# A change to a kernel

A Trainium2 kernel in raw Bass. Each change is traced through the code before it is run; then its result is given, and at the end why.

## The inputs

From the reference program:

~~~python
D_MODEL = 2048
BATCH = 1
SEQ = 512
DEPTH = 1
HEAD_DIM = 128
MIX_WIDTH = D_MODEL
N_RET_HEADS = MIX_WIDTH // HEAD_DIM // 2
N_DIFF_HEADS = MIX_WIDTH // HEAD_DIM // 2
RET_DK = HEAD_DIM
RET_DV = HEAD_DIM
RET_WIDTH = N_RET_HEADS * RET_DV
DIFF_DQK = HEAD_DIM // 2
DIFF_DV = HEAD_DIM
DIFF_WIDTH = N_DIFF_HEADS * DIFF_DV
D_FF = 4 * D_MODEL
RET_CHUNK = 128
Q_BLOCK = 128
ROPE_THETA = 500000.0
RET_THETA = 10000.0
DIFF_ROT_DIM = DIFF_DQK // 4
NORM_EPS = 1e-6
GN_EPS = 1e-5
IN_SPLITS = (RET_WIDTH, RET_WIDTH, RET_WIDTH, RET_WIDTH,
             N_DIFF_HEADS * 2 * DIFF_DQK, N_DIFF_HEADS * 2 * DIFF_DQK, DIFF_WIDTH)
IN_WIDTH = sum(IN_SPLITS)
kernel_name = "hybrid_retention_diffattn_block"
_drawn_inputs = setup_inputs
def setup_inputs(seed: int = 0) -> dict:
    key = jax.random.key(seed)
    ks = jax.random.split(key, 18)
    f32 = jnp.float32
    x = jax.random.normal(ks[0], (BATCH, SEQ, D_MODEL), f32)
    c = jax.random.normal(ks[1], (BATCH, D_MODEL), f32)
    w_ada = jax.random.normal(ks[2], (DEPTH, D_MODEL, 6 * D_MODEL), f32) * (0.5 * D_MODEL ** -0.5)
    b_ada = jax.random.normal(ks[3], (DEPTH, 6 * D_MODEL), f32) * 0.02
    norm1_w = 1.0 + 0.05 * jax.random.normal(ks[4], (DEPTH, D_MODEL), f32)
    norm2_w = 1.0 + 0.05 * jax.random.normal(ks[5], (DEPTH, D_MODEL), f32)
    w_in = jax.random.normal(ks[6], (DEPTH, D_MODEL, IN_WIDTH), f32) * D_MODEL ** -0.5
    ret_gn_w = 1.0 + 0.05 * jax.random.normal(ks[7], (DEPTH, RET_WIDTH), f32)
    diff_lq1 = 0.1 * jax.random.normal(ks[8], (DEPTH, DIFF_DQK), f32)
    diff_lk1 = 0.1 * jax.random.normal(ks[9], (DEPTH, DIFF_DQK), f32)
    diff_lq2 = 0.1 * jax.random.normal(ks[10], (DEPTH, DIFF_DQK), f32)
    diff_lk2 = 0.1 * jax.random.normal(ks[11], (DEPTH, DIFF_DQK), f32)
    diff_subln_w = 1.0 + 0.05 * jax.random.normal(ks[12], (DEPTH, DIFF_WIDTH), f32)
    w_out = jax.random.normal(ks[13], (DEPTH, MIX_WIDTH, D_MODEL), f32) * MIX_WIDTH ** -0.5
    w_mlp1 = jax.random.normal(ks[14], (DEPTH, D_MODEL, D_FF), f32) * D_MODEL ** -0.5
    w_mlp2 = jax.random.normal(ks[15], (DEPTH, D_FF, D_MODEL), f32) * D_FF ** -0.5
    final_norm_w = 1.0 + 0.05 * jax.random.normal(ks[16], (D_MODEL,), f32)
    return {"x": x, "c": c, "w_ada": w_ada, "b_ada": b_ada, "norm1_w": norm1_w,
            "norm2_w": norm2_w, "w_in": w_in, "ret_gn_w": ret_gn_w,
            "diff_lq1": diff_lq1, "diff_lk1": diff_lk1, "diff_lq2": diff_lq2,
            "diff_lk2": diff_lk2, "diff_subln_w": diff_subln_w, "w_out": w_out,
            "w_mlp1": w_mlp1, "w_mlp2": w_mlp2, "final_norm_w": final_norm_w}
def setup_inputs(seed=0):
    import zlib
    import numpy as np
    out = dict(_drawn_inputs(seed))
    spreads = {}
    factors = {'norm1_w': 3.733,
     'ret_gn_w': 8.0,
     'diff_lq1': 5.977,
     'diff_lk1': 64.0,
     'diff_lq2': 64.0,
     'diff_subln_w': 32.2,
     'norm2_w': 8.0,
     'diff_lk2': 8.0}
    for name, (base, spread) in spreads.items():
        noise = np.random.default_rng([zlib.crc32(name.encode()), seed]).standard_normal(out[name].shape)
        drawn = base * np.exp(spread * noise) if base else spread * noise
        out[name] = __import__('jax').numpy.asarray(drawn.astype(out[name].dtype))
    for name, factor in factors.items():
        out[name] = (out[name] * factor).astype(out[name].dtype)
    return out
~~~

## The kernel

This version passes the check below. Parts that the changes do not touch are left out, as marked.

~~~python
from contextlib import ExitStack
import numpy as np
import concourse.bass as bass
from concourse import mybir
F32 = mybir.dt.float32
F32R = mybir.dt.float32r
BF16 = mybir.dt.bfloat16
ALU = mybir.AluOpType
ACT = mybir.ActivationFunctionType
AX_X = mybir.AxisListType.X
P128 = 128
D = 2048
TOK = 512
KT = D // P128
TB = TOK // P128
# ... lines 16 to 20 left out
HALF = D // 2
NORM_EPS = 1e-6
# ... lines 23 to 29 left out
BLOCKS = 8
CHUNK = BLOCKS * P128
NRAW = 4
NW = 2
NADA = 4
NADA_1 = 6
MLP_GROUPS = FF // P128 // BLOCKS
EARLY = 4
FIRST = KT
C_DIF = FIRST + 6 * EARLY + 8 * (NRET - 1 - EARLY)
C_OUT = C_DIF + 6 * NDIF
C_MLP = C_OUT + 2 * KT
PER_GROUP = 4 * BLOCKS
# ... lines 43 to 49 stand in the diff
def norm_columns(n):
    return slice(NORM_BLOCKS[n - 1][0], NORM_BLOCKS[n - 1][-1] + 1)
def half_tokens(part):
    return slice(part * TOK // 2, (part + 1) * TOK // 2)
def squares(m):
    return m + (1 if m >= 2 * KT else 0)
def ada_phase(h):
    if not isinstance(h, int):
# ... lines 58 to 68 left out
GROUP_OF = {k: g for g, ks in enumerate(K_GROUPS) for k in ks}
# ... lines 70 to 72 left out
STRIP = [0, 512, 896, 1152]
STRIPS = 1280
ROWS = [0, 128, 384, 768]
V_B1, V_B, V_N1, V_N2, V_FIN, V_HEAD = 0, 32, 96, 112, 128, 144
N_VEC = 160
class Count:
    def __init__(self, base, *terms):
        self.base, self.terms = base, terms
    def __add__(self, n):
        return Count(self.base + n, *self.terms)
    def value(self, per=1, add=0):
        total = self.base // per + add
        for factor, register in self.terms:
            assert factor % per == 0
            total = (factor // per) * register + total
        return total
    def place(self, ring):
        assert all(factor % ring == 0 for factor, _ in self.terms)
        return self.base % ring
    def above(self, n):
        return bool(self.terms) or self.base >= n
# ... lines 94 to 109 left out
def block_kernel(nc, x_t, c, ada, weights, vecs, lams, rot, decay, ident_in, mask_in, out):
    with ExitStack() as ctx:
        def sb(name, shape, dt=F32):
            return ctx.enter_context(nc.sbuf_tensor(name, shape, dt))
        def sem(name):
            return ctx.enter_context(nc.semaphore(name))
# ... lines 116 to 122 left out
        rows_out = sb("rows_out", [P128, TB, D])
        xy = sb("xy", [P128, KT, TOK])
        vec = sb("vec", [P128, N_VEC])
# ... lines 126 to 128 left out
        inv_d = sb("inv_d", [P128, 1])
        ident = ident_r[:].bitcast(F32)
# ... lines 131 to 133 left out
        modr = sb("modr", [P128, 4, KT])
# ... lines 135 to 139 left out
        tok_v = sb("tok_v", [P128, TB])
        tok_r = sb("tok_r", [P128, TB])
# ... lines 142 to 152 left out
        pair, row = [P128, 2, TOK], [P128, TOK]
        sq, sq_head, ve = in_turn([("sq", pair, F32)], [("sq_head", row, F32), ("ve", row, F32)])
        hf, o_sb, sq_hi = in_turn([("hf", pair, F32)], [("o_sb", row, F32), ("sq_hi", row, F32R)])
        rot_a, rot_b = sb("rot_a", row), sb("rot_b", row)
        ssq, rs0 = in_turn([("ssq", row, F32)], [("rs0", row, F32)])
        r_all, rs1 = in_turn([("r_all", row, F32)], [("rs1", row, F32)])
        sq_lo = sb("sq_lo", row, F32R)
        ssq, rs0, r_all, rs1 = ssq[:], rs0[:], r_all[:], rs1[:]
# ... lines 161 to 165 left out
        def sbh(name, shape, dt=F32):
            return heads.enter_context(nc.sbuf_tensor(name, shape, dt))
# ... lines 168 to 197 left out
        u_hi = sb("u_hi", [P128, BLOCKS, TOK], F32R)
        u_lo = sb("u_lo", [P128, BLOCKS, TOK], F32R)
        relu = sb("relu", [P128, 2, TOK])
        usq = sb("usq", [P128, 2, TOK])
        bank = [ctx.enter_context(nc.psum_tensor(f"bank{i}", [P128, TOK], F32)) for i in range(8)]
        ps_a, ps_b, ps_c, ps_d = bank[4:8]
# ... lines 204 to 209 left out
        hi_ready, lo_ready, chunk_done = sem("hi_ready"), sem("lo_ready"), sem("chunk_done")
# ... lines 211 to 215 left out
        sq_ready, ssq_ready = sem("sq_ready"), sem("ssq_ready")
        mean_done, tok_v_ready, tok_r_ready = sem("mean_done"), sem("tok_v_ready"), sem("tok_r_ready")
# ... lines 218 to 232 left out
        y_part_ready, y_dif_ready, root_gated = sem("y_part_ready"), sem("y_dif_ready"), sem("root_gated")
        top_ready, ntop_ready, prob_ready = sem("top_ready"), sem("ntop_ready"), sem("prob_ready")
        top2_ready, ntop2_ready, prob2_ready = sem("top2_ready"), sem("ntop2_ready"), sem("prob2_ready")
        rtotal_ready, r_first_ready = sem("rtotal_ready"), sem("r_first_ready")
        second_ready, diff_ready, diff_turned = sem("second_ready"), sem("diff_ready"), sem("diff_turned")
        bank_free = [sem(f"bank_free{i}") for i in range(4)]
        relu_ready, u_hi_ready, usq_ready, u_ready = sem("relu_ready"), sem("u_hi_ready"), sem("usq_ready"), sem("u_ready")
# ... lines 240 to 245 stand in the diff
        @block.sync
        def _(sp):
            def load_raw(s):
                r = s.place(NRAW)
                before = s + -NRAW
                if not s.terms and before.base in WHOLE:
                    sp.wait_ge(chunk_done, before.base + 1)
                elif s.above(NRAW):
                    sp.wait_ge(lo_ready, made(before))
                sp.dma_start(raw[:, r], weights[s.value()]).then_inc(raw_landed[r], 16)
            def load_ada(a):
                r = ada_place(a)[0]
                ring = NADA if a.above(A_RET) else NADA_1
                if a.above(ring):
                    sp.wait_ge(dot_done, a.value(1, 1 - ring))
                sp.dma_start(ada_at(r), ada[a.value()]).then_inc(ada_landed[r], 16)
            def load_phase(h, s0, slots):
                part = 0
                for j in range(len(slots)):
                    load_raw(s0 + (j + 2))
# ... lines 266 to 268 left out
                    if j == 2 and (not isinstance(h, int) or h < NRET):
                        sp.wait_ge(strips_ready, h)
                        sp.dma_start(decay_sb[:], decay[h]).then_inc(decay_landed, 16)
            sp.dma_start(silu_c[:], c.partition_broadcast(P128)).then_inc(c_landed, 16)
            for p in range(KT // 2):
                sp.dma_start(xy[:, 2 * p:2 * p + 2], x_t[:, 2 * p:2 * p + 2]).then_inc(x_landed[p], 16)
# ... lines 275 to 283 left out
            with sp.Fori(EARLY + 1, NRET) as h:
                load_phase(h, Count(C_DIF - 8 * NRET, (8, h)), ADA_8)
            sp.wait_ge(k_ready, NRET)
            sp.dma_start(rot_sb[:, 0], rot[1, 0]).then_inc(rot_landed, 16)
            sp.dma_start(rot_sb[:, 1], rot[1, 1]).then_inc(rot_landed, 16)
            load_phase(NRET, Count(C_DIF), ADA_LAST)
            with sp.Fori(0, 10) as i:
                for j in range(4):
                    load_raw(Count(C_DIF + 8 + j, (4, i)))
            for s in range(C_OUT, C_MLP):
                if C_OUT + 4 <= s < C_OUT + 12:
                    p = s - C_OUT - 4
                    sp.wait_ge(act_ready, KT + 2 * p + 2)
                    sp.dma_start(xy[:, 2 * p:2 * p + 2], x_t[:, 2 * p:2 * p + 2]).then_inc(x_landed[p], 16)
                load_raw(Count(s))
                m = (s - C_OUT - 4) // 2
                if s % 2 == C_OUT % 2 and 4 <= m < 12:
                    for a in range(4):
                        load_ada(Count(A_RET + 2 * C_GATE2 + 4 * (m - 4) + a))
            with sp.Fori(0, (N_CHUNKS - C_MLP) // 4) as i:
# ... lines 304 to 313 stand in the diff
        def _(pe):
            def split_products(pairs, s, done=chunk_done):
                w = w_place(s)
                pe.wait_ge(hi_ready, made(s))
                for i, acc, hi, lo, first, _, ready in pairs:
                    if ready is not None:
                        pe.wait_ge(*ready)
                    stationary = w_hi[:, w, i * P128:(i + 1) * P128]
                    pe.matmul(acc, stationary, hi, start=first, stop=False)
                    pe.matmul(acc, stationary, lo, start=False, stop=False)
                pe.wait_ge(lo_ready, made(s))
                for i, acc, hi, _, _, last, _ in pairs:
                    mm = pe.matmul(acc, w_lo[:, w, i * P128:(i + 1) * P128], hi, start=False, stop=last)
                if done is not None:
                    mm.then_inc(done, 1)
            def tile_chunk(s, b, half):
                split_products([(i, bank[b][:], act_hi[:, 8 * half + i], act_lo[:, 8 * half + i],
                                 half == 0 and i == 0, half == 1 and i == BLOCKS - 1, None)
                                for i in range(BLOCKS)], s)
            def first_chunk(k):
                split_products([(i, bank[i][:], act_hi[:, k], act_lo[:, k], k == 0, k == KT - 1,
                                 (act_ready, SPLIT.index(k) + 1) if i == 0 else None) for i in range(BLOCKS)], Count(k))
            def whole_chunk(k):
                pe.wait_ge(raw_landed[k % NRAW], 16 * (k // NRAW + 1))
                pe.wait_ge(h_ready, WHOLE.index(k) + 1)
                for i in range(BLOCKS):
                    mm = pe.matmul(bank[i][:], raw[:, k % NRAW, i * P128:(i + 1) * P128], xy[:, k],
                                   start=k == 0, stop=k == KT - 1)
                mm.then_inc(chunk_done, 1)
            def quad_chunk(s, j, ready0):
                split_products([(i, bank[i % 4][:], act_hi[:, 2 * j + i // 4], act_lo[:, 2 * j + i // 4],
                                 j == 0 and i < 4, j == 7 and i >= 4,
                                 (act_ready, ready0 + 2 * j + i // 4 + 1) if i % 4 == 0 else None)
                                for i in range(BLOCKS)], s)
            def tile_part(s, b, half, part, done):
                cols = half_tokens(part)
                split_products([(i, bank[b][:, cols], act_hi[:, 8 * half + i, cols], act_lo[:, 8 * half + i, cols],
                                 half == 0 and i == 0, half == 1 and i == BLOCKS - 1, None)
                                for i in range(BLOCKS)], s, done)
            def quad_part(s, j, part, between, done):
                cols, w = half_tokens(part), w_place(s)
                hi_count, lo_count = (0, 0) if part == 0 else (2 * KT, 2 * KT)
                pe.wait_ge(hi_ready, made(s))
                for k in (2 * j, 2 * j + 1):
                    pe.wait_ge(act_hi_half_ready if part == 0 else act_hi_ready, hi_count + k + 1)
                    for moving, ready, count in ((act_hi, None, 0),
                                                 (act_lo, act_half_ready if part == 0 else act_ready, lo_count + k + 1)):
                        if ready is not None:
                            pe.wait_ge(ready, count)
                        for t in range(4):
                            i = 4 * (k % 2) + t
                            pe.matmul(bank[t][:, cols], w_hi[:, w, i * P128:(i + 1) * P128], moving[:, k, cols],
# ... lines 366 to 369 left out
                for k in (2 * j, 2 * j + 1):
                    for t in range(4):
                        i = 4 * (k % 2) + t
                        mm = pe.matmul(bank[t][:, cols], w_lo[:, w, i * P128:(i + 1) * P128], act_hi[:, k, cols],
                                       start=False, stop=False)
                if done is not None:
                    mm.then_inc(done, 1)
            def token_sums(n):
                pe.wait_ge(ssq_ready, NORM_SQUARES[n - 1])
                for tb in NORM_BLOCKS[n - 1]:
                    mm = pe.matmul(ps_a[:, tb:tb + 1], ssq[:, tb * P128:(tb + 1) * P128], inv_d[:], start=True, stop=True)
                mm.then_inc(mean_done, 1)
            def token_spread(n):
                pe.wait_ge(tok_r_ready, n)
                for tb in NORM_BLOCKS[n - 1]:
                    mm = pe.matmul(ps_b[:, tb * P128:(tb + 1) * P128], tok_r[:, tb:tb + 1].broadcast_to([P128, P128]),
                                   ident, start=True, stop=True)
                mm.then_inc(spread_done, 1)
# ... lines 388 to 391 left out
            def ret_scores(hp):
                pe.wait_ge(q_ready, hp + 1)
                pe.wait_ge(k_ready, hp + 1)
                for jb, (acc, at) in enumerate([(ps_a, 0), (ps_b, 0), (ps_c, 0), (ps_c, 256)]):
                    n = TOK - jb * P128
                    keys = slice(jb * P128, (jb + 1) * P128)
                    mm = exact_product(acc[:, at:at + n], (k_hi[:, keys], k_lo[:, keys]),
                                       (q_hi[:, jb * P128:], q_lo[:, jb * P128:]))
                mm.then_inc(scores_done, 1)
            def dif_scores(hp, blocks, done):
                for ib, banks, at in blocks:
                    n = (ib + 1) * P128
                    queries = slice(ib * P128, (ib + 1) * P128)
                    for i, (q, k) in enumerate(((q_hi, k_hi), (q_hi, k_lo), (q_lo, k_hi))):
                        for comp, acc in enumerate(banks):
                            rows = slice(comp * DQK, (comp + 1) * DQK)
                            mm = pe.matmul(acc[:, at:at + n], q[rows, queries], k[rows, 0:n], start=i == 0, stop=i == 2)
                mm.then_inc(done, 1)
# ... lines 410 to 417 left out
            def turn_v(hp):
                pe.wait_ge(v_ready, hp + 1)
                for tb in range(TB):
                    tokens = slice(tb * P128, (tb + 1) * P128)
                    mm = pe.transpose(ps_d[:, tokens], v_sb[:, tokens], ident)
                mm.then_inc(v_turned, 1)
            def turn_diff(hp):
                pe.wait_ge(diff_ready, hp - NRET + 1)
                for jb, (acc, at) in enumerate([(ps_a, 0), (ps_b, 0), (ps_c, 0), (ps_c, 256)]):
                    for ib in range(jb, TB):
                        to = at + (ib - jb) * P128
                        mm = pe.transpose(acc[:, to:to + P128],
                                          prob[:, 0, ROWS[ib] + jb * P128:ROWS[ib] + (jb + 1) * P128], ident)
                mm.then_inc(diff_turned, 1)
            def head_out(hp):
                pe.wait_ge(strips_ready, hp + 1)
                pe.wait_ge(v_tok_ready, hp + 1)
                for jb in range(TB):
                    mm = pe.matmul(ps_a[:, jb * P128:], v_tok[:, jb], strips[:, STRIP[jb]:STRIP[jb] + TOK - jb * P128],
                                   start=(jb == 0), stop=(jb == TB - 1), skip_group_check=True)
                mm.then_inc(o_done, 1)
# ... lines 439 to 486 left out
            with pe.Fori(1, 3) as g:
                for t in range(4):
                    pe.wait_ge(bank_free[t], g)
                    for half in range(2):
                        tile_chunk(Count(C_OUT + 2 * t + half, (8, g)), t, half)
            for t in range(3):
                pe.wait_ge(bank_free[t], 3)
                for half in range(2):
                    tile_chunk(Count(C_OUT + 24 + 2 * t + half), t, half)
            pe.wait_ge(bank_free[3], 3)
            last = C_MLP - 2
            tile_part(Count(last), 3, 0, 0, None)
            tile_part(Count(last + 1), 3, 1, 0, tile_half_done)
            tile_part(Count(last), 7, 0, 1, chunk_done)
            token_sums(2)
            tile_part(Count(last + 1), 7, 1, 1, chunk_done)
            token_spread(2)
            def up_tile(g, t, q, s):
                pe.wait_ge(bank_free[t], 4 * g + 4)
# ... lines 506 to 508 left out
            def down_tile(g, t, q, s, first_wait):
                pe.wait_ge(bank_free[t], 4 * g + 4 + q)
                split_products([(i, bank[t][:], u_hi[:, i], u_lo[:, i], i == 0, i == BLOCKS - 1,
                                 (u_ready, 8 * g + i + 1) if first_wait else None) for i in range(BLOCKS)], s)
            def up_group(g, s0):
                with pe.Fori(0, 2) as q:
                    for t in range(4):
                        up_tile(g, t, q, Count(s0.base + 2 * t, *s0.terms, (8, q)))
            def down_group(g, s0):
                with pe.Fori(0, 4) as q:
                    for t in range(4):
                        down_tile(g, t, q, Count(s0.base + t, *s0.terms, (4, q)), t == 0)
            for t in range(4):
                pe.wait_ge(bank_free[t], 4)
            quad_part(Count(C_MLP), 0, 0, lambda: token_sums(3), None)
            quad_part(Count(C_MLP + 1), 1, 0, lambda: token_spread(3), None)
            for j in range(2):
                quad_part(Count(C_MLP + j), j, 1, None, chunk_done)
# ... lines 527 to 534 left out
            g = MLP_GROUPS - 1
            s0 = Count(C_MLP + PER_GROUP * g)
            up_group(g, s0)
            def turn_tile(m):
                pe.wait_ge(z_ready, m + 1)
                if m >= 2:
                    pe.wait_ge(tile_ready, m - 1)
                for tb in range(TB):
# ... lines 543 to 555 stand in the diff
                r, w = s.place(NRAW), w_place(s)
                act.wait_ge(raw_landed[r], 16 * s.value(NRAW, 1))
                before = w_before(s)
                if before is not None:
                    act.wait_ge(chunk_done, before)
                nc.scalar.activation(w_hi[:, w], raw[:, r], ACT.Copy).then_inc(hi_ready, 1)
            def spread(n):
                act.wait_ge(spread_done, n)
                cols = norm_tokens(n)
                nc.scalar.activation(r_all[:, cols], ps_b[:, cols], ACT.Copy).then_inc(r_all_ready, 1)
            def modulated_hi(n, k):
                act.wait_ge(hf_ready, KT * n + k + 1)
                shift = mod1[:, k, 1:2] if n == 0 else modr[:, 1, k:k + 1]
                if n == 0 and k in WHOLE:
                    nc.scalar.activation(xy[:, k], hf[:, k % 2], ACT.Identity, bias=shift).then_inc(h_ready, 1)
                nc.scalar.activation(act_hi[:, k], hf[:, k % 2], ACT.Identity, bias=shift).then_inc(act_hi_ready, 1)
            def modulated_hi_part(k, part):
                cols = half_tokens(part)
                act.wait_ge(*((hf_half_ready, k + 1) if part == 0 else (hf_ready, KT + k + 1)))
                nc.scalar.activation(act_hi[:, k, cols], hf[:, k % 2, cols], ACT.Identity, bias=modr[:, 1, k:k + 1])\
                    .then_inc(act_hi_half_ready if part == 0 else act_hi_ready, 1)
            def square_part(part):
                m = 2 * KT - 1
                cols = half_tokens(part)
                act.wait_ge(*((bank_free[3], 4) if part == 0 else (x_last_ready, 1)))
                act.wait_ge(ssq_ready, m - 1)
                nc.scalar.activation(sq[:, m % 2, cols], xy[:, KT - 1, cols], ACT.Square).then_inc(sq_ready, 1)
            def square_x(m, x_wait):
                act.wait_ge(*x_wait)
                ring = 4 if m < KT else 2
                if m % KT >= ring:
                    act.wait_ge(ssq_ready, squares(m) - ring + 1)
                nc.scalar.activation(square_at(m), xy[:, m % KT], ACT.Square).then_inc(sq_ready, 1)
            def take_gate(h, source, s_end):
                act.wait_ge(chunk_done, s_end.value())
                to = xy[:, NRET + h] if isinstance(h, int) else xy[:, bass.ds(h + NRET, 1)].squeeze(1)
                nc.scalar.activation(to, source[:], ACT.Silu).then_inc(gate_ready, 1)
            def take_v(h, s_end):
                act.wait_ge(chunk_done, s_end.value())
                if not isinstance(h, int) or h > 0:
                    act.wait_ge(v_turned, h)
                nc.scalar.activation(v_sb[:], bank[2][:], ACT.Copy).then_inc(v_ready, 1)
            def round_rotated(n, to):
                act.wait_ge(rotated, n)
                nc.scalar.activation(to[:], rot_a, ACT.Copy).then_inc(rotated_hi, 1)
            def take_v_tok(hp):
                act.wait_ge(v_turned, hp + 1)
                nc.scalar.activation(v_tok[:].rearrange("p a b -> p (a b)"), ps_d[:], ACT.Copy).then_inc(v_tok_ready, 1)
            def centre_v(hp):
                act.wait_ge(v_turned, hp + 1)
                act.wait_ge(v_mean_ready, hp + 1)
                for tb in range(TB):
                    op = nc.scalar.activation(v_tok[:, tb], ps_d[:, tb * P128:(tb + 1) * P128], ACT.Identity,
                                              bias=v_mean[:, tb:tb + 1])
                op.then_inc(v_tok_ready, 1)
            def take_o(hp):
                act.wait_ge(o_done, hp + 1)
                nc.scalar.activation(sq_hi, ps_a[:], ACT.Square, scale=0.5)
                nc.scalar.activation(sq_head, ps_a[:], ACT.Square, scale=0.5).then_inc(sq_head_ready, 1)
                if not isinstance(hp, int) or hp >= 1:
                    act.wait_ge(y_part_ready, hp)
                nc.scalar.activation(o_sb, ps_a[:], ACT.Copy).then_inc(o_ready, 1)
            def square_o(hp):
                act.wait_ge(o_ready, hp + 1)
                nc.scalar.activation(sq_hi, o_sb, ACT.Square, scale=0.5)
                nc.scalar.activation(sq_head, o_sb, ACT.Square, scale=0.5).then_inc(sq_head_ready, 1)
            def second_term(hp):
                act.wait_ge(r_first_ready, hp - NRET + 1)
                for ib in range(TB):
                    cols = slice(ROWS[ib], ROWS[ib] + (ib + 1) * P128)
                    op = nc.scalar.activation(prob[:, 1, cols], prob[:, 1, cols], ACT.Copy, scale=r_first[:, ib:ib + 1])
                op.then_inc(second_ready, 1)
            def rough_root(hp):
                act.wait_ge(half_ready, 2)
                act.wait_ge(ve_ready, hp + 1)
                nc.scalar.activation(rs0, ve, ACT.Ln, scale=LN_SCALE).then_inc(ln_ready, 1)
                act.wait_ge(ln_ready, hp + 1)
                nc.scalar.activation(rs0, rs0, ACT.Exp, scale=-0.5, bias=ln_shift[:, 0:1]).then_inc(rs0_ready, 1)
            def softmax(hp, blocks, ready, done):
# ... lines 635 to 643 left out
                e.then_inc(done, 1)
# ... lines 645 to 664 left out
            act.dma_start(vec[:], vecs).then_inc(vec_landed, 16)
# ... lines 666 to 704 left out
            def split_y(k):
# ... lines 706 to 709 left out
                nc.scalar.activation(act_hi[:, k], xy[:, k], ACT.Copy).then_inc(act_hi_ready, 1)
# ... lines 711 to 722 left out
            round_w(Count(C_OUT + 9))
            for m in range(4):
                square_x(KT + m, (bank_free[m % 4], m // 4 + 1))
            for g in range(1, 4):
                for t in range(4):
                    for half in range(2 if (g, t) != (1, 0) else 1):
                        if (g, t, half) == (3, 3, 1):
                            square_part(0)
                        round_w(Count(C_OUT + 8 * g + 2 * t + half + (1 if (g, t) != (1, 0) else 2)))
                    m = 4 * g + t
                    if m < KT - 1:
                        square_x(KT + m, (bank_free[m % 4], m // 4 + 1))
# ... lines 735 to 738 left out
            round_w(Count(C_MLP + 1))
# ... lines 740 to 744 left out
            for j in range(1, 8):
# ... lines 746 to 748 left out
                round_w(Count(C_MLP + j + 1))
            def take_u(g, i, t, s_end):
                n = 8 * g + i
                act.wait_ge(chunk_done, s_end.value())
                if not isinstance(n, int) or n >= 2:
                    act.wait_ge(u_ready, n - 1)
                nc.scalar.activation(relu[:, t % 2], bank[t][:], ACT.Relu).then_inc(relu_ready, 1)
                act.wait_ge(relu_ready, n + 1)
                nc.scalar.activation(u_hi[:, i], relu[:, t % 2], ACT.Square).then_inc(u_hi_ready, 1)
            def up_quad(g, q, s0):
                for t in range(4):
                    for half in range(2):
                        round_w(s0 + (2 * t + half + 1))
                    take_u(g, 4 * q + t, t, s0 + (2 * t + 2))
            def down_group(s0):
                with act.Fori(0, 4) as q:
                    for t in range(4):
                        round_w(Count(s0.base + t + 1, *s0.terms, (4, q)))
            for t in range(4):
                take_u(0, t, t, Count(C_MLP + 8))
            up_quad(0, 1, Count(C_MLP + 8))
            down_group(Count(C_MLP + 16))
            with act.Fori(1, MLP_GROUPS - 1) as g:
                with act.Fori(0, 2) as q:
                    up_quad(g, q, Count(C_MLP, (PER_GROUP, g), (8, q)))
                down_group(Count(C_MLP + 16, (PER_GROUP, g)))
            g = MLP_GROUPS - 1
# ... lines 776 to 793 stand in the diff
                r, w = s.place(NRAW), w_place(s)
                dve.wait_ge(hi_ready, made(s))
                nc.vector.tensor_tensor(w_lo[:, w], raw[:, r], w_hi[:, w].bitcast(F32), ALU.subtract).then_inc(lo_ready, 1)
            def dot_ada(a, to):
                r, landed = ada_place(a)
                dve.wait_ge(ada_landed[r], 16 * landed)
                half = a.base % 2
                nc.vector.tensor_tensor_reduce(ada_at(r), ada_at(r), silu_c[:, half * HALF:(half + 1) * HALF],
                                               1.0, 0.0, ALU.mult, ALU.add, to).then_inc(dot_done, 1)
            def dots1(k, e):
                dot_ada(Count(4 * k + e), part1[:, k, e // 2, e % 2:e % 2 + 1])
            def modulation1(g):
                ks = slice(K_GROUPS[g][0], K_GROUPS[g][-1] + 1)
                n = len(K_GROUPS[g])
                dve.wait_ge(dot_done, 4 * ks.stop)
                nc.vector.tensor_tensor(sum1[:, 0:n], part1[:, ks, :, 0], part1[:, ks, :, 1], ALU.add).then_inc(mod_summed, 1)
                dve.wait_ge(mod_summed, g + 1)
                bias = vec[:, V_B1 + 2 * ks.start:V_B1 + 2 * ks.stop].rearrange("p (a b) -> p a b", b=2)
                nc.vector.tensor_tensor(mod1[:, ks], sum1[:, 0:n], bias, ALU.add).then_inc(mod_ready, 1)
                dve.wait_ge(mod_ready, g + 1)
                nc.vector.scalar_tensor_tensor(amul[:, 0, ks], mod1[:, ks, 0], 1.0,
                                               vec[:, V_N1 + ks.start:V_N1 + ks.stop], ALU.add, ALU.mult)\
                    .then_inc(scale_ready, 1)
            def token_mean(n):
                dve.wait_ge(mean_done, n)
                cols = norm_columns(n)
                nc.vector.tensor_scalar(tok_v[:, cols], ps_a[:, cols], NORM_EPS, None, ALU.add).then_inc(tok_v_ready, 1)
            def normed(n, k):
# ... lines 822 to 827 left out
                nc.vector.scalar_tensor_tensor(hf[:, k % 2], xy[:, k], amul[:, n, k:k + 1], r_all, ALU.mult, ALU.mult)\
                    .then_inc(hf_ready, 1)
            def modulated_rest(n, k):
                shift = mod1[:, k, 1:2] if n == 0 else modr[:, 1, k:k + 1]
                dve.wait_ge(act_hi_ready, 2 * KT * n + k + 1)
                nc.vector.scalar_tensor_tensor(act_lo[:, k], hf[:, k % 2], shift, act_hi[:, k].bitcast(F32),
                                               ALU.add, ALU.subtract).then_inc(act_ready, 1)
            def whole_rest(k):
                dve.wait_ge(h_ready, WHOLE.index(k) + 1)
                dve.wait_ge(act_hi_ready, k + 1)
                nc.vector.tensor_tensor(act_lo[:, k], xy[:, k], act_hi[:, k].bitcast(F32), ALU.subtract).then_inc(act_ready, 1)
            def normed_part(k, part):
                cols = half_tokens(part)
# ... lines 841 to 844 left out
                nc.vector.scalar_tensor_tensor(hf[:, k % 2, cols], xy[:, k, cols], amul[:, 1, k:k + 1], r_all[:, cols],
                                               ALU.mult, ALU.mult).then_inc(hf_half_ready if part == 0 else hf_ready, 1)
            def modulated_rest_part(k, part):
                cols = half_tokens(part)
                dve.wait_ge(*((act_hi_half_ready, k + 1) if part == 0 else (act_hi_ready, 2 * KT + k + 1)))
                nc.vector.scalar_tensor_tensor(act_lo[:, k, cols], hf[:, k % 2, cols], modr[:, 1, k:k + 1],
                                               act_hi[:, k, cols].bitcast(F32), ALU.add, ALU.subtract)\
                    .then_inc(act_half_ready if part == 0 else act_ready, 1)
            def residual_part(part):
                m, cols = KT - 1, half_tokens(part)
                dve.wait_ge(*((tile_half_done, 1) if part == 0 else (chunk_done, C_MLP)))
                nc.vector.scalar_tensor_tensor(xy[:, m, cols], bank[3 + 4 * part][:, cols], modr[:, 0, m:m + 1], xy[:, m, cols],
                                               ALU.mult, ALU.add).then_inc(bank_free[3] if part == 0 else x_last_ready, 1)
            def sum_square_part(part):
                m, cols = 2 * KT - 1, half_tokens(part)
                dve.wait_ge(sq_ready, m + 1 + part)
                dve.wait_ge(ssq_ready, m)
                nc.vector.tensor_tensor(ssq[:, cols], ssq[:, cols], sq[:, m % 2, cols], ALU.add).then_inc(ssq_ready, 1)
            def sum_square(m):
                dve.wait_ge(sq_ready, squares(m) + 1)
                if m % KT:
                    dve.wait_ge(ssq_ready, squares(m))
                    nc.vector.tensor_tensor(ssq, ssq, square_at(m), ALU.add).then_inc(ssq_ready, 1)
                else:
                    nc.vector.tensor_copy(ssq, square_at(m)).then_inc(ssq_ready, 1)
            def rotate(h, src, s_end, read, is_k, dif):
                n = 2 * h + is_k
                dve.wait_ge(chunk_done, s_end.value())
# ... lines 873 to 880 left out
                if dif:
# ... lines 882 to 884 left out
                    nc.vector.tensor_tensor(rot_b, rot_b, sin, ALU.mult).then_inc(turned, 1)
                    dve.wait_ge(turned, n - 2 * NRET + 1)
                else:
                    nc.vector.tensor_tensor(rot_b[0:64], src[64:128], sin[64:128], ALU.mult)
                    nc.vector.tensor_tensor(rot_b[64:128], src[0:64], sin[0:64], ALU.mult).then_inc(read, 1)
                    dve.wait_ge(read, h + 1)
                nc.vector.tensor_tensor(rot_a, rot_a, rot_b, ALU.add).then_inc(rotated, 1)
# ... lines 892 to 903 left out
            def means_of_v(hp):
# ... lines 905 to 907 left out
                nc.vector.tensor_scalar(v_mean[:], v_sum[:], -1.0 / HD, None, ALU.mult).then_inc(v_mean_ready, 1)
            def var_eps(hp):
                dve.wait_ge(var_done, hp + 1)
                nc.vector.tensor_scalar(ve, ps_c[:], 4.0, GN_EPS, ALU.mult, ALU.add).then_inc(ve_ready, 1)
            def refine_root(hp):
                dve.wait_ge(rs0_ready, hp + 1)
                nc.vector.scalar_tensor_tensor(rs1, ve, -0.5, rs0, ALU.mult, ALU.mult).then_inc(newton, 1)
                dve.wait_ge(newton, 2 * hp + 1)
                nc.vector.tensor_tensor(rs1, rs1, rs0, ALU.mult).then_inc(newton, 1)
                dve.wait_ge(newton, 2 * hp + 2)
                nc.vector.scalar_tensor_tensor(rs1, rs1, 1.5, rs0, ALU.add, ALU.mult).then_inc(rs_ready, 1)
            def finish_ret(hp):
# ... lines 920 to 927 left out
                nc.vector.scalar_tensor_tensor(to, o_sb, weight, rs1, ALU.mult, ALU.mult).then_inc(y_part_ready, 1)
                dve.wait_ge(y_part_ready, hp + 1)
                nc.vector.tensor_tensor(to, to, gate, ALU.mult).then_inc(y_ret_ready, 1)
# ... lines 931 to 935 left out
            def finish_dif(hp):
                refine_root(hp)
                dve.wait_ge(rs_ready, hp + 1)
                nc.vector.scalar_tensor_tensor(rs1, ve, MEAN_TOP, rs1, ALU.is_lt, ALU.mult).then_inc(root_gated, 1)
# ... lines 940 to 942 left out
                nc.vector.scalar_tensor_tensor(to, o_sb, weight, rs1, ALU.mult, ALU.mult).then_inc(y_dif_ready, 1)
            def row_tops(hp, blocks, scores, found, ready):
# ... lines 945 to 955 left out
                cols = [t[:].rearrange("p (a b) -> p a b", a=2)[:, :, first:first + 2] for t in (ntop, top)]
                nc.vector.tensor_scalar(cols[0], cols[1], -QK_SCALE, None, ALU.mult).then_inc(ready, 1)
# ... lines 958 to 961 left out
            def factors(hp):
# ... lines 963 to 967 left out
                nc.vector.tensor_scalar(r_first[:], rtotal[:, 4:8], neg_lam[:, 0:1], None, ALU.mult).then_inc(r_first_ready, 1)
            def combine(hp):
                dve.wait_ge(second_ready, hp - NRET + 1)
                for ib in range(TB):
                    cols = slice(ROWS[ib], ROWS[ib] + (ib + 1) * P128)
# ... lines 973 to 983 left out
            def modulation_sum(n, col, width, dots):
# ... lines 985 to 991 left out
                nc.vector.tensor_tensor(to, sumr[:, 0:width], bias, ALU.add).then_inc(modr_ready, 1)
# ... lines 993 to 1038 left out
            nc.vector.memset(inv_d[:], 1.0 / D).then_inc(const_ready, 1)
            dve.wait_ge(const_ready, 1)
            nc.vector.tensor_scalar(inv_hd[:], ones[:], 1.0 / HD, None, ALU.mult).then_inc(const_ready, 1)
# ... lines 1042 to 1053 left out
            for g, ks in enumerate(K_GROUPS):
# ... lines 1055 to 1073 left out
                if g == 4:
# ... lines 1075 to 1080 left out
                    nc.vector.tensor_scalar(dif_w, dif_w, 1.0 - LAM_INIT, None, ALU.mult).then_inc(setup_ready, 1)
# ... lines 1082 to 1101 left out
            def split_y(k):
                dve.wait_ge(act_hi_ready, KT + k + 1)
                nc.vector.tensor_tensor(act_lo[:, k], xy[:, k], act_hi[:, k].bitcast(F32), ALU.subtract).then_inc(act_ready, 1)
# ... lines 1105 to 1132 left out
            def residual(part, m, t, s_end):
                dve.wait_ge(chunk_done, s_end.value())
# ... lines 1135 to 1138 left out
                nc.vector.scalar_tensor_tensor(to, bank[t][:], gate_col, to, ALU.mult, ALU.add).then_inc(bank_free[t], 1)
# ... lines 1140 to 1175 left out
            token_mean(3)
# ... lines 1177 to 1180 left out
            rest_w(Count(C_MLP + 1))
# ... lines 1182 to 1186 left out
            for j in range(1, 8):
# ... lines 1188 to 1192 left out
                rest_w(Count(C_MLP + j + 1))
            def rest_u(g, i, t):
                n = 8 * g + i
                dve.wait_ge(relu_ready, n + 1)
                nc.vector.tensor_tensor(usq[:, t % 2], relu[:, t % 2], relu[:, t % 2], ALU.mult).then_inc(usq_ready, 1)
                dve.wait_ge(usq_ready, n + 1)
                dve.wait_ge(u_hi_ready, n + 1)
                nc.vector.tensor_tensor(u_lo[:, i], usq[:, t % 2], u_hi[:, i].bitcast(F32), ALU.subtract).then_inc(u_ready, 1)
            def up_quad(g, q, s0):
                for t in range(4):
                    for half in range(2):
                        rest_w(s0 + (2 * t + half + 1))
                    rest_u(g, 4 * q + t, t)
            def down_group(s0):
                with dve.Fori(0, 4) as q:
                    for t in range(4):
                        done = Count(s0.base + t + 1, *s0.terms, (4, q))
                        rest_w(done)
                        residual(3, 4 * q + t, t, done)
# ... lines 1212 to 1218 left out
                    up_quad(g, q, Count(C_MLP, (PER_GROUP, g), (8, q)))
                down_group(Count(C_MLP + 16, (PER_GROUP, g)))
            g = MLP_GROUPS - 1
            s0 = C_MLP + PER_GROUP * g
            with dve.Fori(0, 2) as q:
                up_quad(g, q, Count(s0, (8, q)))
            def take_tile(m):
# ... lines 1226 to 1245 stand in the diff
                pool.wait_ge(tok_v_ready, n)
                cols = norm_columns(n)
                nc.gpsimd.tensor_tensor(tok_r[:, cols], tok_v[:, cols], minus_half[:, cols], ALU.pow).then_inc(tok_r_ready, 1)
            def rest_rotated(n, to_hi, to_lo, ready):
                pool.wait_ge(rotated_hi, n)
                nc.gpsimd.tensor_tensor(to_lo[:], rot_a, to_hi[:].bitcast(F32), ALU.subtract).then_inc(ready, 1)
            def rest_q(h):
# ... lines 1253 to 1261 left out
            token_root(1)
# ... lines 1263 to 1266 left out
                square_rest(h - 1)
                rest_k(h)
            for h in range(NRET + 1, NRET + NDIF):
                rest_q(h)
                square_rest(h - 1)
                rest_k(h)
            square_rest(NRET + NDIF - 1)
# ... lines 1274 to 1279 stand in the diff
def tile_chunks(blocks, ms):
    n_k = blocks.shape[0]
    b = blocks[:, ms].reshape(n_k // BLOCKS, BLOCKS, len(ms), P128, P128)
    return b.transpose(2, 0, 3, 1, 4).reshape(-1, P128, CHUNK)
def first_chunks(blocks, ms):
    return blocks[:, ms].transpose(0, 2, 1, 3).reshape(-1, P128, CHUNK)
def quad_chunks(blocks, ms):
    b = blocks[:, ms].reshape(8, 2, 4, P128, P128)
    return b.transpose(0, 3, 1, 2, 4).reshape(-1, P128, CHUNK)
def weight_chunks(w_in, w_out, w1, w2):
# ... lines 1290 to 1295 left out
    for g in range(MLP_GROUPS):
        ms = list(range(BLOCKS * g, BLOCKS * g + BLOCKS))
# ... lines 1298 to 1300 left out
def ada_rows(w_ada):
    cols = w_ada.T.reshape(6, KT, P128, 2, HALF).transpose(0, 1, 3, 2, 4)
    first = np.stack([cols[1], cols[0]], axis=1).reshape(-1, P128, HALF)
    rest = np.stack([cols[2], cols[3], cols[4], cols[5]]).reshape(-1, P128, HALF)
# ... lines 1305 to 1359 left out
~~~

## The check

Each version is built for the chip and then run in the instruction-level simulator with its race detector on. The run must end, and the outputs must be finite and agree with the reference within bounds. A version can fail by a data race, a semaphore race, a deadlock, NaN or inf, wrong values, a read of memory that it has not written, or a refusal by the build. The simulator fills memory that was never written with NaN and refuses most reads of bytes that still belong to an earlier tile.

## Change 1, to the kernel above

~~~diff
--- before.py
+++ after.py
@@ -43,7 +43,7 @@
 N_CHUNKS = C_MLP + PER_GROUP * MLP_GROUPS
 A_RET = 4 * KT
 N_ADA = 12 * KT
-NORM_BLOCKS = ((0, 1, 2, 3), (0, 1), (2, 3), (0, 1, 2, 3))
+NORM_BLOCKS = ((0, 1, 2, 3), (0, 1), (2, 3), (0, 1), (2, 3))
 NORM_SQUARES = (KT, 2 * KT, 2 * KT + 1, 3 * KT + 1)
 def norm_tokens(n):
     return slice(NORM_BLOCKS[n - 1][0] * P128, (NORM_BLOCKS[n - 1][-1] + 1) * P128)
@@ -240,6 +240,7 @@
         tile_half_done, x_last_ready = sem("tile_half_done"), sem("x_last_ready")
         hf_half_ready, act_hi_half_ready, act_half_ready = sem("hf_half_ready"), sem("act_hi_half_ready"), sem("act_half_ready")
         z_ready, z_turned, tile_ready = sem("z_ready"), sem("z_turned"), sem("tile_ready")
+        x_part_ready = sem("x_part_ready")
         scaled_v, scaled_s = sem("scaled_v"), sem("scaled_s")
         out_written = sem("out_written")
         block = ctx.enter_context(nc.Block())
@@ -304,10 +305,10 @@
                 for j in range(4):
                     load_raw(Count(C_MLP + j, (4, i)))
             for tb in range(TB):
-                if tb < 3:
-                    sp.wait_ge(scaled_v, tb + 1)
+                if tb % 2 == 0:
+                    sp.wait_ge(scaled_v, tb // 2 + 1)
                 else:
-                    sp.wait_ge(scaled_s, 1)
+                    sp.wait_ge(scaled_s, tb // 2 + 1)
                 sp.dma_start(out[tb * P128:(tb + 1) * P128, :], rows_out[:, tb]).then_inc(out_written, 16)
             sp.wait_ge(out_written, 16 * TB)
         @block.tensor
@@ -543,13 +544,44 @@
                     mm = pe.transpose(bank[4 + m % 2][:, tb * P128:(tb + 1) * P128],
                                       hf[:, m % 2, tb * P128:(tb + 1) * P128], ident)
                 mm.then_inc(z_turned, 1)
-            for m in range(KT):
+            def down_part(b, s, part, done):
+                cols = half_tokens(part)
+                split_products([(i, bank[b][:, cols], u_hi[:, i, cols], u_lo[:, i, cols], i == 0, i == BLOCKS - 1, None)
+                                for i in range(BLOCKS)], s, done)
+            def turn_part(m, part, n):
+                pe.wait_ge(z_ready, n)
+                pe.wait_ge(tile_ready, n - 2)
+                for tb in (2 * part, 2 * part + 1):
+                    tokens = slice(tb * P128, (tb + 1) * P128)
+                    mm = pe.transpose(bank[4 + m % 2][:, tokens], hf[:, m % 2, tokens], ident)
+                mm.then_inc(z_turned, 1)
+            def last_sums(part):
+                pe.wait_ge(bank_free[part], 4 + 4 * g + 4)
+                pe.wait_ge(ssq_ready, NORM_SQUARES[2] + KT - 1 + part)
+                pe.wait_ge(sq_ready, NORM_SQUARES[2] + KT + 2 * part)
+                blocks = (2 * part, 2 * part + 1)
+                for n, source in enumerate((ssq, sq[:, 1])):
+                    for tb in blocks:
+                        mm = pe.matmul(bank[part][:, tb:tb + 1], source[:, tb * P128:(tb + 1) * P128], inv_d[:],
+                                       start=n == 0 and tb == blocks[0], stop=n == 1, skip_group_check=True)
+                mm.then_inc(mean_done, 1)
+            for m in range(KT - 2):
                 down_tile(g, m % 4, m // 4, s0 + (16 + m), m == 0)
                 if m >= 1:
                     turn_tile(m - 1)
-            turn_tile(KT - 1)
-            pe.wait_ge(tile_ready, KT - 1)
-            token_sums(4)
+            pe.wait_ge(bank_free[2], 4 + 4 * g + 3)
+            down_part(2, s0 + 30, 0, tile_half_done)
+            turn_tile(KT - 3)
+            pe.wait_ge(bank_free[3], 4 + 4 * g + 3)
+            down_part(3, s0 + 31, 0, tile_half_done)
+            turn_part(KT - 2, 0, KT - 1)
+            down_part(6, s0 + 30, 1, chunk_done)
+            turn_part(KT - 1, 0, KT)
+            last_sums(0)
+            down_part(7, s0 + 31, 1, chunk_done)
+            turn_part(KT - 2, 1, KT + 1)
+            turn_part(KT - 1, 1, KT + 2)
+            last_sums(1)
         @block.scalar
         def _(act):
             def round_w(s):
@@ -776,18 +808,33 @@
             s0 = C_MLP + PER_GROUP * g
             with act.Fori(0, 2) as q:
                 up_quad(g, q, Count(s0, (8, q)))
-            for m in range(KT):
-                if m < KT - 1:
-                    round_w(Count(s0 + 17 + m))
+            def last_part(m, part, n):
+                cols = half_tokens(part)
+                act.wait_ge(x_part_ready, n)
+                act.wait_ge(ssq_ready, squares(2 * KT + m) - 1)
+                nc.scalar.activation(sq[:, m % 2, cols], xy[:, m, cols], ACT.Square).then_inc(sq_ready, 1)
+                act.wait_ge(z_turned, m - 1)
+                nc.scalar.activation(hf[:, m % 2, cols], xy[:, m, cols], ACT.Copy,
+                                     scale=vec[:, V_FIN + m:V_FIN + m + 1]).then_inc(z_ready, 1)
+            def scale_row(tb):
+                act.wait_ge(tok_r_ready, 4 + tb // 2)
+                act.wait_ge(tile_ready, KT + 2 * (tb // 2))
+                row = rows_out[:, tb]
+                nc.scalar.activation(row, row, ACT.Copy, scale=tok_r[:, tb:tb + 1]).then_inc(scaled_s, 1)
+            for m in range(KT - 2):
+                round_w(Count(s0 + 17 + m))
                 square_x(2 * KT + m, (bank_free[m % 4], 4 + 4 * g + m // 4 + 1))
                 if m >= 2:
                     act.wait_ge(z_turned, m - 1)
                 nc.scalar.activation(hf[:, m % 2], xy[:, m], ACT.Copy,
                                      scale=vec[:, V_FIN + m:V_FIN + m + 1]).then_inc(z_ready, 1)
-            act.wait_ge(tok_r_ready, 4)
-            act.wait_ge(tile_ready, KT)
-            last = rows_out[:, 3]
-            nc.scalar.activation(last, last, ACT.Copy, scale=tok_r[:, 3:4]).then_inc(scaled_s, 1)
+            round_w(Count(s0 + 31))
+            last_part(KT - 2, 0, 1)
+            last_part(KT - 1, 0, 2)
+            last_part(KT - 2, 1, 3)
+            scale_row(1)
+            last_part(KT - 1, 1, 4)
+            scale_row(3)
         @block.vector
         def _(dve):
             def rest_w(s):
@@ -1226,20 +1273,53 @@
                 dve.wait_ge(z_turned, m + 1)
                 nc.vector.tensor_copy(rows_out[:, :, m * P128:(m + 1) * P128],
                                       bank[4 + m % 2][:].rearrange("p (a b) -> p a b", a=TB)).then_inc(tile_ready, 1)
-            for m in range(KT):
-                if m < KT - 1:
-                    rest_w(Count(s0 + 17 + m))
+            def residual_last(m, part, b, done, count):
+                cols = half_tokens(part)
+                dve.wait_ge(done, count)
+                nc.vector.scalar_tensor_tensor(xy[:, m, cols], bank[b][:, cols], modr[:, 3, m:m + 1], xy[:, m, cols],
+                                               ALU.mult, ALU.add).then_inc(x_part_ready, 1)
+            def take_part(m, part, n):
+                dve.wait_ge(z_turned, n)
+                blocks = slice(2 * part, 2 * part + 2)
+                nc.vector.tensor_copy(rows_out[:, blocks, m * P128:(m + 1) * P128],
+                                      bank[4 + m % 2][:, half_tokens(part)].rearrange("p (a b) -> p a b", a=2))\
+                    .then_inc(tile_ready, 1)
+            def add_square_part(part):
+                cols, done = half_tokens(part), NORM_SQUARES[2] + KT - 2 + part
+                dve.wait_ge(sq_ready, NORM_SQUARES[2] + KT - 1 + 2 * part)
+                dve.wait_ge(ssq_ready, done)
+                nc.vector.tensor_tensor(ssq[:, cols], ssq[:, cols], sq[:, 0, cols], ALU.add).then_inc(ssq_ready, 1)
+            def last_mean(part):
+                n, cols = 4 + part, slice(2 * part, 2 * part + 2)
+                dve.wait_ge(mean_done, n)
+                nc.vector.tensor_scalar(tok_v[:, cols], bank[part][:, cols], NORM_EPS, None, ALU.add).then_inc(tok_v_ready, 1)
+            def scale_row(tb):
+                dve.wait_ge(tok_r_ready, 4 + tb // 2)
+                dve.wait_ge(tile_ready, KT + 2 * (tb // 2))
+                row = rows_out[:, tb]
+                nc.vector.tensor_scalar(row, row, tok_r[:, tb:tb + 1], None, ALU.mult).then_inc(scaled_v, 1)
+            for m in range(KT - 2):
+                rest_w(Count(s0 + 17 + m))
                 residual(3, m, m % 4, Count(s0 + 17 + m))
                 if m >= 1:
                     take_tile(m - 1)
                 sum_square(2 * KT + m)
-            take_tile(KT - 1)
-            token_mean(4)
-            dve.wait_ge(tok_r_ready, 4)
-            dve.wait_ge(tile_ready, KT)
-            for tb in range(3):
-                tile = rows_out[:, tb]
-                nc.vector.tensor_scalar(tile, tile, tok_r[:, tb:tb + 1], None, ALU.mult).then_inc(scaled_v, 1)
+            rest_w(Count(s0 + 31))
+            residual_last(KT - 2, 0, 2, tile_half_done, 2)
+            take_tile(KT - 3)
+            add_square_part(0)
+            residual_last(KT - 1, 0, 3, tile_half_done, 3)
+            take_part(KT - 2, 0, KT - 1)
+            residual_last(KT - 2, 1, 6, chunk_done, s0 + 31)
+            take_part(KT - 1, 0, KT)
+            last_mean(0)
+            add_square_part(1)
+            scale_row(0)
+            residual_last(KT - 1, 1, 7, chunk_done, s0 + 32)
+            take_part(KT - 2, 1, KT + 1)
+            take_part(KT - 1, 1, KT + 2)
+            last_mean(1)
+            scale_row(2)
         @block.gpsimd
         def _(pool):
             def token_root(n):
@@ -1274,6 +1354,7 @@
             token_root(2)
             token_root(3)
             token_root(4)
+            token_root(5)
 def blocks_of(w):
     k, m = w.shape
     return w.reshape(k // P128, P128, m // P128, P128).transpose(0, 2, 1, 3)
~~~

### Trace

1. The diff in order.
 - `NORM_BLOCKS`: norm 4 becomes blocks (0, 1), and norm 5 is (2, 3). `NORM_SQUARES` stays at (16, 32, 33, 49).
 - New semaphore `x_part_ready`.
 - SP: output waits on `scaled_v` and `scaled_s` alternate by row.
 - PE: tiles 14 and 15 of the last down group are split by token half into banks 2, 3 (part 0) and 6, 7 (part 1). Half transposes go to banks 4 and 5, mean sums to banks 0 and 1. `tile_half_done`, `chunk_done`, `z_turned` and `mean_done` are incremented.
 - ACT: `last_part` writes `sq` and `hf` halves; `scale_row` takes rows 1 and 3.
 - DVE: half residuals, half copies to `rows_out`, half sums in `ssq`, two means, rows 0 and 2.
 - Pool: `token_root(5)`.

2. Square counts. `squares(m)` is m+1 from m = 32, and norm 3 leaves both counters at 33. The shortened loops run m = 0..13, giving `sq_ready` 47 and `ssq_ready` 47. The four `last_part` calls, (14,0), (15,0), (14,1), (15,1), take `sq_ready` to 48, 49, 50, 51. `add_square_part(0)` waits 33+15 = 48 and `ssq_ready` 47; part 1 waits 50 and 48. `last_sums` waits `ssq_ready` 48/49 and `sq_ready` 49/51. Each wait names the producing increment.

3. Is a `sq` slot overwritten early? `last_part(14, ...)` waits `ssq_ready` 46, which is the sum of m = 12 in this group (index 44), the last reader of slot 0. For m = 15 the wait is 47, the sum of index 45, slot 1. The second halves touch columns 256:512 only. PE reads `sq[:, 1]` directly and nothing rewrites it. Index 47 is never added into `ssq`, so the total is squares 0..14 in `ssq` plus square 15 through PE: each counted once.

4. Weight slots. ACT rounds s0+17..s0+30 in the loop and then s0+31, the same sequence as before; DVE matches it. Both slots must survive two passes of PE. `round_w(s0+31)` waits for its slot's previous chunk, s0+29, and no rounding follows, so s0+30 and s0+31 stay intact. The tuples in `down_part` have the seven fields that `split_products` unpacks, and `u_ready` was waited for at m = 0.

5. `chunk_done` reaches s0+30 after tile 13. Part 0 of each tile increments `tile_half_done` instead, from 1 (left by the earlier `tile_part`) to 2 and 3; part 1 gives `chunk_done` s0+31 and s0+32. DVE waits exactly 2, 3, s0+31 and s0+32. In DVE `s0` is an integer and in PE a `Count`, and each use suits its type.

6. Banks. Bank 2 needs `bank_free[2]` at 4g+7, meaning residual 10 was read; bank 3 the same with residual 11. `start=i == 0` clears the bank's bits, and only columns 0:256 are written and read. Are banks 6 and 7 still owned by old readers? Bank 7 was read by `residual_part(1)`, a DVE instruction that precedes the increment to `ssq_ready` 33 for which `token_sums(3)` waited. Bank 6 was last `ps_c` in the heads; the printed chain `var_done`, `ve_ready`, `rs0_ready` and on to the y values covers the variance read. DVE reads bank 2 while PE fills bank 3, and later bank 3 while PE fills 6: different banks, no collision.

7. Transposes. Loop values leave `z_ready` 14; `last_part` makes 15, 16, 17, 18, matching n = 15..18 in `turn_part`. `turn_tile(13)` leaves `z_turned` 14, and the parts make 15..18, matching `take_part`. Overwriting bank 4 at n = 15 needs `tile_ready` 13 (tile 12 taken); bank 5 at 16 needs 14; bank 4 again at 17 needs 15, the copy of (14,0); bank 5 at 18 needs 16. Every write therefore follows the last reader of the whole bank, not just of its half. On `hf`, ACT waits `z_turned` 13 for m = 14 and 14 for m = 15, the transposes of tiles 12 and 13.

8. `last_sums`. Bank 0 held tiles 0, 4, 8, 12; the wait on `bank_free[0]` at 4g+8 is the fourth residual. Bank 1 ends likewise with tile 13. Do interleaved columns lose a partial sum? Only the first matmul has start. The Trainium skill's PSUM page says that clears bits for the whole bank over the written quadrants, and a later matmul without it overwrites where the bit is clear. So column 0 is started, column 1 overwrites on a clear bit, then both accumulate the `sq[:, 1]` product. Neither is cleared in between. M = 128 covers all quadrants. Operands are F32 in SBUF, with `inv_d` of one column as in `token_sums`.

9. Roots. `mean_done` goes 3, 4, 5; `last_mean` reads the same bank and columns 0:2 or 2:4. `tok_v_ready` 4 and 5 feed `token_root(4)` and `(5)`, whose `norm_columns` give 0:2 and 2:4. `tok_r` columns 0:2 were last read by PE's spread, earlier in PE order than the matmul that raised `mean_done` to 4; the tensor-engine page of the Trainium skill states matmuls complete in program order. Pool's write of columns 2:4 does not touch what `scale_row(0)` or `(1)` reads.

10. Outputs. Rows 0 and 1 need `tile_ready` 16: copies (14,0) and (15,0) are 15 and 16. Rows 2 and 3 need 18. DVE's later copies write `rows_out[:, 2:4]`, apart from ACT's row 1. SP: row 0 at `scaled_v` 1, row 1 at `scaled_s` 1, row 2 at `scaled_v` 2, row 3 at `scaled_s` 2. All match the order of scaling.

11. Residual reads: `x_part_ready` 1..4 is raised for (14,0), (15,0), (14,1), (15,1), the exact order of ACT's waits. The earlier write of `xy[:, 14]` lies behind the `bank_free[2]` count that PE awaited, so DVE's wait on PE's increment covers it too; `xy[:, 15]` goes through `bank_free[3]`.

12. Could the three queues close a cycle? Residual (14,0) needs PE's first part only. ACT's (14,0) follows; DVE takes tile 13 after `turn_tile(13)`, then adds. PE's bank 3 part needs `rest_w(s0+31)`, issued before that residual. Residual (15,0) lets ACT reach `z_ready` 16. PE does part 6, turns (15,0), and `last_sums(0)` needs `ssq_ready` 48 and `sq_ready` 49, both available. DVE then takes the mean; `add_square_part(1)` needs ACT's (14,1), fed by `chunk_done` s0+31, already raised. ACT's `scale_row(1)` needs the root after mean 4 and `tile_ready` 16, neither depending on ACT's next step. PE's bank 7 part waits on nothing new. DVE's (15,1) residual feeds ACT's (15,1), then PE's turn at `z_ready` 18 and `last_sums(1)`. Every wait points backwards; no cycle.

13. Each semaphore that the changed code raises is raised by one engine only, so no two engines' increments can meet one wait on it. SBUF use does not grow, and one semaphore is added; the total in use cannot be formed from the printed lines.

14. No fault found. The riskiest new access is the interleaved accumulation in banks 0 and 1, closed by `start=n == 0 and tb == blocks[0]` together with the `bank_free[part]` wait. What remains uncertain is the omitted lines, such as `square_at` and the hidden readers of bank 6. The forecast is a pass.

Verdict before the run: it passes the check (chance of passing: 90 in 100).

### Result

The version passed the check. It also gave the right result on a Trainium2 chip.

## Why change 1 passed

A near version deadlocked:

~~~text
DeadlockException: Deadlock detected!
simulate(): machine quiescent with 23 timeline(s) still parked — deadlock:
  The program has branches, so an instruction said to be still to come may never run.
  Core 0: PE is stuck at I-5797 (Matmult, kernel.py:565): sq_ready (Sem140) is 51 and must be >= 52. Everything found on this core that adds to it has run; ACT I-7327 (Activation, kernel.py:815) is the last in program order.
  Core 0: PL is stuck at I-9852 (TensorTensor, kernel.py:1328): tok_v_ready (Sem143) is 4 and must be >= 5. DVE I-9738 (TensorScalarPtr, kernel.py:1295) would add 1, but DVE is stuck at it.
[cut]
~~~

From that version to this one:

~~~diff
--- before.py
+++ after.py
@@ -559,5 +559,5 @@
                 pe.wait_ge(bank_free[part], 4 + 4 * g + 4)
                 pe.wait_ge(ssq_ready, NORM_SQUARES[2] + KT - 1 + part)
-                pe.wait_ge(sq_ready, NORM_SQUARES[2] + KT + 1 + 2 * part)
+                pe.wait_ge(sq_ready, NORM_SQUARES[2] + KT + 2 * part)
                 blocks = (2 * part, 2 * part + 1)
                 for n, source in enumerate((ssq, sq[:, 1])):
~~~

The place most easily broken is `last_sums`, the only reader that takes the last tile's squares straight from `sq[:, 1]`. Square 15 is never added to `ssq`, so the usual `ssq_ready` wait does not cover it.

Before the last group `sq_ready` stands at 33. Fourteen full squares bring it to 47. The `last_part` calls for (14, 0), (15, 0), (14, 1) and (15, 1) bring it to 48, 49, 50 and 51. `pe.wait_ge(sq_ready, NORM_SQUARES[2] + KT + 2 * part)` asks for 49 and 51, which are exactly the two halves of square 15. The companion wait asks `ssq_ready` for 48 and 49, the two `add_square_part` results.

The near version has `KT + 1 + 2 * part`, so it asks for 50 and 52. The first is met by (14, 1), whose residual needs only work that PE issues before `last_sums(0)`. The second cannot be met: the message says `sq_ready` "is 51 and must be >= 52" and that everything found that adds to it has run. `last_mean(1)` then most likely lacks `mean_done` 5, which fits DVE being stuck and Pool lacking `tok_v_ready` 5.

The rule is from the code and the message: a wait must not exceed the increments that exist. A count one lower would name square 14's half; the read of square 15's half would then be ordered only through the preceding `turn_part(KT - 1, ...)`, whose `z_ready` count ACT raises after that square (not run).

The trace in hindsight. The forecast was right. Step 2 decided it: it counted `sq_ready` to 51 and matched "49/51" to `last_sums`, which is precisely what the near version gets wrong. Step 3 adds that square 15 reaches the mean only through PE, and step 12 that the queues close no cycle. 

Some closings rest on left-out lines: the weight slots in step 4 (`w_place`, `w_before`), the readers of bank 6 in step 6, and the single-engine claim in step 13. Step 14 names only some of these. The simulator pass shows no race or deadlock there in the run made. The separate chip run shows the right result, not that every ordering is safe on every run.

To carry over. When a tile's work is split into halves and one consumer bypasses the running sum, count every increment of the semaphore it waits on, from the last known value to the final one, and check that each wait names the exact producing half and stays within the total.
